# Batching the value matmuls of both attention branches by four, with new pacing costs and a new split of PSUM banks between scores and outputs

A Trainium2 kernel in Tile, reviewed for correctness before it was run.

## The reference

~~~python
import math
import jax, jax.numpy as jnp
from jax import lax
import numpy as np
D_MODEL = 1024
BATCH = 1
SEQ = 2048
DEPTH = 1
DEC_BATCH = 1
DEC_SEQ = 32
PAST_LEN = 2048
CHUNK = 64
N_META = 16
HEAD_DIM = 64
SB_HEADS = 8
FOX_HEADS = 8
SB_WIDTH = SB_HEADS * HEAD_DIM
FOX_WIDTH = FOX_HEADS * HEAD_DIM
MIX_WIDTH = SB_WIDTH + FOX_WIDTH
IN_WIDTH = 4 * SB_WIDTH + 4 * FOX_WIDTH + FOX_HEADS
Q_BLOCK = 128
EPS = 1e-6
kernel_name = 'hymba_stickbreak_fox_stream_step'
def rmsnorm(x, g):
    xf = x.astype(jnp.float32)
    y = xf * lax.rsqrt(jnp.mean(xf * xf, axis=-1, keepdims=True) + EPS)
    return (y * g.astype(jnp.float32)).astype(x.dtype)
def project(h, g_norm, w_in, b_f):
    B, T, _ = h.shape
    u = rmsnorm(h, g_norm) @ w_in
    s, f = SB_WIDTH, FOX_WIDTH
    qa, ka, va, ga, qb, kb, vb, gb, fl = jnp.split(
        u, [s, 2 * s, 3 * s, 4 * s, 4 * s + f, 4 * s + 2 * f, 4 * s + 3 * f, 4 * s + 4 * f], axis=-1)
    heads = lambda t, n: t.reshape(B, T, n, HEAD_DIM)
    logf = jax.nn.log_sigmoid(fl.astype(jnp.float32) + b_f.astype(jnp.float32))
    return (heads(qa, SB_HEADS), heads(ka, SB_HEADS), heads(va, SB_HEADS), ga,
            heads(qb, FOX_HEADS), heads(kb, FOX_HEADS), heads(vb, FOX_HEADS), gb, logf)
def combine(h, oa, ga, ob, gb, w_out):
    B, T, _ = h.shape
    mixed = jnp.concatenate([oa.reshape(B, T, SB_WIDTH) * jax.nn.silu(ga),
                             ob.reshape(B, T, FOX_WIDTH) * jax.nn.silu(gb)], axis=-1)
    return h + mixed @ w_out
def sb_block(q, k, v, q_start):
    Tq, Tk = q.shape[1], k.shape[1]
    z = jnp.einsum('bqhd,bkhd->bhqk', q, k).astype(jnp.float32) * (1.0 / math.sqrt(HEAD_DIM))
    t_idx = q_start + jnp.arange(Tq)[:, None]
    s_idx = jnp.arange(Tk)[None, :]
    before = s_idx < t_idx
    log_keep = jnp.where(before, jax.nn.log_sigmoid(-z), 0.0)
    later = lax.cumsum(log_keep, axis=3, reverse=True) - log_keep
    w = jnp.where(before, jnp.exp(jax.nn.log_sigmoid(z) + later), 0.0)
    return jnp.einsum('bhqk,bkhd->bqhd', w.astype(v.dtype), v)
def fox_block(q, k, v, c, q_start):
    Tq, Tk = q.shape[1], k.shape[1]
    logits = jnp.einsum('bqhd,bkhd->bhqk', q, k).astype(jnp.float32) * (1.0 / math.sqrt(HEAD_DIM))
    c_q = jnp.transpose(c[:, q_start:q_start + Tq], (0, 2, 1))
    c_k = jnp.transpose(c, (0, 2, 1))
    decay = c_q[:, :, :, None] - c_k[:, :, None, :]
    causal = jnp.arange(Tk)[None, :] <= (q_start + jnp.arange(Tq)[:, None])
    p = jax.nn.softmax(jnp.where(causal, logits + decay, -jnp.inf), axis=-1)
    return jnp.einsum('bhqk,bkhd->bqhd', p.astype(v.dtype), v)
def attend_prompt(qa, ka, va, qb, kb, vb, logf):
    L = qa.shape[1]
    c = jnp.cumsum(logf, axis=1)
    oa, ob = [], []
    for start in range(0, L, Q_BLOCK):
        end = min(start + Q_BLOCK, L)
        oa.append(sb_block(qa[:, start:end], ka[:, :end], va[:, :end], start))
        ob.append(fox_block(qb[:, start:end], kb[:, :end], vb[:, :end], c[:, :end], start))
    return jnp.concatenate(oa, axis=1), jnp.concatenate(ob, axis=1)
def attend_sample(qa, ka, va, qb, kb, vb, logf, ck_a, cv_a, ck_b, cv_b, clogf):
    P = ck_a.shape[1]
    ka_all = jnp.concatenate([ck_a.astype(ka.dtype), ka], axis=1)
    va_all = jnp.concatenate([cv_a.astype(va.dtype), va], axis=1)
    kb_all = jnp.concatenate([ck_b.astype(kb.dtype), kb], axis=1)
    vb_all = jnp.concatenate([cv_b.astype(vb.dtype), vb], axis=1)
    c = jnp.cumsum(jnp.concatenate([clogf.astype(jnp.float32), logf], axis=1), axis=1)
    return sb_block(qa, ka_all, va_all, P), fox_block(qb, kb_all, vb_all, c, P)
def setup_inputs(seed: int = 0) -> dict:
    key = jax.random.key(seed)
    ks = jax.random.split(key, 14)
    nrm = jax.random.normal
    return {
        'x_prompt': nrm(ks[0], (BATCH, SEQ, D_MODEL), jnp.float32),
        'x_sample': nrm(ks[1], (DEC_BATCH, DEC_SEQ, D_MODEL), jnp.float32),
        'cache_a_k': nrm(ks[2], (DEPTH, DEC_BATCH, PAST_LEN, SB_HEADS, HEAD_DIM), jnp.float32),
        'cache_a_v': nrm(ks[3], (DEPTH, DEC_BATCH, PAST_LEN, SB_HEADS, HEAD_DIM), jnp.float32),
        'cache_b_k': nrm(ks[4], (DEPTH, DEC_BATCH, PAST_LEN, FOX_HEADS, HEAD_DIM), jnp.float32),
        'cache_b_v': nrm(ks[5], (DEPTH, DEC_BATCH, PAST_LEN, FOX_HEADS, HEAD_DIM), jnp.float32),
        'cache_b_logf': jax.nn.log_sigmoid(3.0 + nrm(ks[6], (DEPTH, DEC_BATCH, PAST_LEN, FOX_HEADS), jnp.float32)),
        'meta_tokens': nrm(ks[7], (N_META, D_MODEL), jnp.float32),
        'norm_g': 1.0 + 0.1 * nrm(ks[8], (DEPTH, D_MODEL), jnp.float32),
        'w_in': nrm(ks[9], (DEPTH, D_MODEL, IN_WIDTH), jnp.float32) * D_MODEL ** -0.5,
        'b_f': 2.0 + 2.0 * jax.random.uniform(ks[10], (DEPTH, FOX_HEADS), jnp.float32),
        'w_out': nrm(ks[11], (DEPTH, MIX_WIDTH, D_MODEL), jnp.float32) * MIX_WIDTH ** -0.5,
        'final_g': 1.0 + 0.1 * nrm(ks[12], (D_MODEL,), jnp.float32),
    }
def reference(x_prompt, x_sample, cache_a_k, cache_a_v, cache_b_k, cache_b_v, cache_b_logf,
              meta_tokens, norm_g, w_in, b_f, w_out, final_g):
    B = x_prompt.shape[0]
    meta = jnp.broadcast_to(meta_tokens[None].astype(x_prompt.dtype), (B, N_META, D_MODEL))
    hp = jnp.concatenate([meta, x_prompt], axis=1)
    hs = x_sample
    pak, pav, pbk, pbv, pbl = [], [], [], [], []
    sak, sav, sbk, sbv, sbl = [], [], [], [], []
    for l in range(DEPTH):
        qa, ka, va, ga, qb, kb, vb, gb, lf = project(hp, norm_g[l], w_in[l], b_f[l])
        oa, ob = attend_prompt(qa, ka, va, qb, kb, vb, lf)
        hp = combine(hp, oa, ga, ob, gb, w_out[l])
        pak.append(ka); pav.append(va); pbk.append(kb); pbv.append(vb); pbl.append(lf)
        qa, ka, va, ga, qb, kb, vb, gb, lf = project(hs, norm_g[l], w_in[l], b_f[l])
        oa, ob = attend_sample(qa, ka, va, qb, kb, vb, lf, cache_a_k[l], cache_a_v[l],
                               cache_b_k[l], cache_b_v[l], cache_b_logf[l])
        hs = combine(hs, oa, ga, ob, gb, w_out[l])
        sak.append(ka); sav.append(va); sbk.append(kb); sbv.append(vb); sbl.append(lf)
    y_prompt = rmsnorm(hp, final_g)[:, N_META:]
    y_sample = rmsnorm(hs, final_g)
    return (y_prompt, y_sample,
            jnp.stack(pak), jnp.stack(pav), jnp.stack(pbk), jnp.stack(pbv), jnp.stack(pbl),
            jnp.stack(sak), jnp.stack(sav), jnp.stack(sbk), jnp.stack(sbv), jnp.stack(sbl))
_drawn_inputs = setup_inputs
def setup_inputs(seed=0):
    import zlib
    import numpy as np
    out = dict(_drawn_inputs(seed))
    spreads = {}
    factors = {'cache_a_k': 2.682, 'cache_b_logf': 23.356}
    for name, (base, spread) in spreads.items():
        noise = np.random.default_rng([zlib.crc32(name.encode()), seed]).standard_normal(out[name].shape)
        drawn = base * np.exp(spread * noise) if base else spread * noise
        out[name] = __import__('jax').numpy.asarray(drawn.astype(out[name].dtype))
    for name, factor in factors.items():
        out[name] = (out[name] * factor).astype(out[name].dtype)
    return out
~~~

## The kernel before

This version passed the check below.

Parts that the change does not touch are left out, as marked.

~~~python
from contextlib import ExitStack
import concourse.bass as bass
import concourse.tile as tile
from concourse import mybir
from concourse._compat import with_exitstack
F32 = mybir.dt.float32
F32R = mybir.dt.float32r
BF16 = mybir.dt.bfloat16
AF = mybir.ActivationFunctionType
ALU = mybir.AluOpType
AX = mybir.AxisListType
PSUM = bass.MemoryType.PSUM
DRAM = bass.MemoryType.DRAM
NX = 2048
NS = 32
NM = 16
TQ = NX + NS
T = NX + NS + NM
D = 1024
KT = 8
NB = 16
NT = 17
SEC = 512
XC = 262
X0 = 1
X1 = 5
XP = 2
MD = 1
ON_V = ('g0', 'g1')
SECS = 2048
EPS = 1e-6
NEG = -1e30
XQ = 260
XK = 262
CH_Q = [(c * XQ, min(XQ, TQ - c * XQ)) for c in range(-(-TQ // XQ))]
CH_K = [(c * XK, min(XK, T - c * XK)) for c in range(-(-T // XK))]
R0 = 1.0
N0 = 12
EP = 0
LD = 3
LM = 2
ES = 0
EC = 0
MP = 0
# ... lines 45 to 47 left out
SKEW = 1
FINE = ('k1', 'q1', 'k0')
NOP = 2
TF = 2
SH = {}
PIN = {'q1': ('DV', 'PE')}
Q0 = 112
Q1 = 4
HB = 0.5
MW = 2
NL = 2.5
NR = 5000.0
KX = 4
WARM = 40
CH_R = [(0, 384), (384, 384), (768, 384), (1152, 384), (1536, 560)]
CH_V = [(c * 256, 256) for c in range(7)] + [(1792, 304)]
# ... lines 64 to 68 left out
def trunk_step_kernel(ctx, tc, x_all, x_T, x_K, ca_kT, ca_v, cb_kT, cb_v, cb_lfT, norm_g, w_in, b_f, w_out,
# ... lines 70 to 83 left out
    dram = ctx.enter_context(tc.tile_pool(name="dram", bufs=1, space=DRAM))
    def scratch(name, shape, dt=F32R):
        return dram.tile(shape, dt, tag=name, name=name)
# ... lines 87 to 102 left out
    const = ctx.enter_context(tc.tile_pool(name="const", bufs=1))
    first_t = const.tile([128, 1], F32, name="first_t")
    nc.vector.memset(first_t, 1.0)
    nc.scalar.activation(first_t, first_t, AF.Sqrt)
    ones_r = const.tile([128, 128], F32R, name="ones_r")
    ones_t = f32(ones_r)
    nc.gpsimd.memset(ones_t, 1.0)
    fl = const.tile([128, NT, 8], F32, name="fl")
    nc.gpsimd.memset(fl, 0.0)
    ident = const.tile([128, 128], F32, name="ident")
    ident16 = const.tile([128, 128], BF16, name="ident16")
    b_bc = const.tile([128, 8], F32, name="b_bc")
    masks16 = const.tile([128, 512], BF16, name="masks16")
    nc.vector.memset(masks16, 1.0)
    mask16 = [masks16[:, 0:128], masks16[:, 128:256], masks16[:, 256:512]]
    smasks = const.tile([128, 2 * NS], BF16, name="smasks")
    smask = [smasks[:, 0:NS], smasks[:, NS:2 * NS]]
    pick = const.tile([8, 128], F32R, name="pick")
    ident_r = const.tile([128, 128], F32R, name="ident_r")
    rows6 = const.tile([70, 4], F32, name="rows6")
    g_col = const.tile([128, KT], F32, name="g_col")
    r_all = const.tile([128, NT], F32, name="r_all")
    nc.gpsimd.memset(r_all, 1.0)
    w_p = ctx.enter_context(tc.tile_pool(name="w_p", bufs=2))
    st_p = ctx.enter_context(tc.tile_pool(name="st_p", bufs=2))
    ps_a = ctx.enter_context(tc.tile_pool(name="ps_a", bufs=2, space=PSUM))
    ps_t = ctx.enter_context(tc.tile_pool(name="ps_t", bufs=2, space=PSUM))
# ... lines 130 to 147 left out
    def load_unit(src, cols, kt, nm, g=None, raw1=None):
        hi = w_p.tile([128, KT * 264], F32R, tag="whi", name=f"whi{nm}")
        lo = w_p.tile([128, KT * 264], F32R, tag="wlo", name=f"wlo{nm}")
        hi, lo = ([a[:, k * cols:(k + 1) * cols] for k in range(kt)] for a in (hi, lo))
        raw = {}
        def load(i):
            raw[i] = raw1 if i and raw1 is not None else w_p.tile([128, 4 * 264], F32, tag="wraw",
# ... lines 155 to 171 left out
        if nm[:2] in FINE:
            part = [[lambda i=i: load(i)] + [lambda: None] * NOP + [lambda i=i, k=k: split(i, (k, k + 1)) for k in (0, 2)]
                    for i in range(2)]
            return (hi, lo), part[0] + part[1]
        return (hi, lo), [lambda: load(0), lambda: split(0), lambda: load(1), lambda: split(1)]
    xq = []
    def xtick():
        if xq:
            f = xq.pop(0)
            if f:
                f()
# ... lines 183 to 187 left out
    class Units:
# ... lines 189 to 195 left out
        def tick(self):
# ... lines 197 to 200 left out
            if self.prep:
                self.prep.pop(0)()
            elif self.next and self.next.prep:
                self.next.prep.pop(0)()
        def ready(self):
            while self.prep:
                self.prep.pop(0)()
    def mm3(out, a_h, a_l, b_h, b_l, cost):
        n = len(a_h)
        for k in range(n):
            nc.tensor.matmul(out, a_h[k], b_h[k], start=(k == 0), stop=False)
            nc.tensor.matmul(out, a_h[k], b_l[k], start=False, stop=False)
            nc.tensor.matmul(out, a_l[k], b_h[k], start=False, stop=(k == n - 1))
            yield 3 * cost
    ks_ = range(KT)
    def late(gen, todo, ahead=None, tick=None):
        for i, c in enumerate(gen):
# ... lines 218 to 220 left out
            if i == 1:
                if todo:
                    todo.pop()()
                if ahead:
                    ahead()
    class SecT(Units):
# ... lines 227 to 239 left out
        def run(self):
# ... lines 241 to 253 left out
            for c, (a, n, us) in enumerate(seq):
# ... lines 255 to 262 left out
                for i, (p, b, m) in enumerate(order):
# ... lines 264 to 267 left out
                    ps = self.acc.tile([128, SEC], F32, tag="acc", name=f"psT{nm}_{b}_{p}")
                    hi, lo = self.un[p // 2]
                    pc = slice((p % 2) * 128, (p % 2) * 128 + 128)
                    yield from late(mm3(ps[:, :m], [hi[k][:, pc] for k in ks_], [lo[k][:, pc] for k in ks_],
                                        [xh(k, b, m) for k in ks_], [xl(k, b, m) for k in ks_], m / 2.4), todo,
                                    self.ahead and (lambda p=p, b=b, m=m: self.ahead(p, b, m)), self.tick)
                    def put(ps=ps, p=p, b=b, m=m, xr=xr, end=a + n if i + 1 == len(order) else 0):
                        self.evac(ps, p, b, m, xr(b, m))
                        self.upto = max(self.upto, end)
                    todo.append(put)
            if self.next:
                self.next.ready()
                self.next.prepare(1)
            todo.pop()()
    def stage(nm, dt=F32, tag=None):
        return st_p.tile([128, SEC + 4], dt, tag=tag, name=nm)
    def stage2(nm, n):
        t = st_p.tile([128, 2 * SEC], F32R, tag="hl", name=nm).rearrange("p (x n) -> p x n", x=2)
# ... lines 286 to 309 left out
    class SecV(Units):
# ... lines 311 to 340 left out
        def run(self):
# ... lines 342 to 350 left out
            for i, (a, n) in enumerate(chunks):
# ... lines 352 to 361 left out
                for j, (t, u) in enumerate(order):
# ... lines 363 to 369 left out
                    ps = self.acc.tile([128, SEC], F32, tag="acc", name=f"psv{s}{u}{t}")
                    yield from late(mm3(ps[:r, :c], [xh(k, t * 128, r) for k in ks_],
                                        [xl(k, t * 128, r) for k in ks_], hi, lo, c / 2.4), todo,
                                    None, self.tick)
                    todo.append(lambda ps=ps, u=u, t=t, r=r, c=c: self.evac(ps, u, t, r, c))
            if self.next:
                self.next.ready()
                self.next.prepare(1)
            todo.pop()()
            self.done = True
    og = []
# ... lines 381 to 395 left out
    def evac_g(s):
        def f(ps, p, a, n, xr):
# ... lines 398 to 404 left out
            nc.vector.tensor_tensor(sg, gf, sg, ALU.mult)
            o, rb = og.pop()
            nc.gpsimd.tensor_tensor(o, o, rb, ALU.mult)
            nc.vector.tensor_tensor(o, o, sg, ALU.mult)
            dma(m_s[1][:, p, a:a + n], o)
        return f
    def decay(past):
# ... lines 412 to 431 left out
        pt = ps_t.tile([128, SEC], F32, tag="pt", name="ptf_t")
        r = NS + NM
        nc.tensor.transpose(pt[:8, :r], fl[:r, NB, :], ident[:r, :r])
        tail = const.tile([8, r], F32, name="lf_tail")
# ... lines 436 to 459 left out
        def from_tok(t4):
            def f(n):
                pt = ps_t.tile([128, SEC], F32, tag="pt", name=f"ptf{t4}")
# ... lines 463 to 465 left out
            return f
        yield from run([(from_tok(4 * j), j * SEC, SEC) for j in range(4)] + [(lambda n: tail[:, NS:], TQ, NM)],
            put_p, "p", 1)
        yield 2
        yield from run([(lambda n: tail[:, :NS], 0, NS)] +
            [(lambda n, j=j: past[:, j * SEC:j * SEC + n], NS + j * SEC, SEC) for j in range(4)], put_s, "s", 1)
    def newton(a, rr, b, ss):
        nc.vector.tensor_scalar(a, ss, 1.0 / D, EPS, ALU.mult, ALU.add)
# ... lines 474 to 479 left out
    class Pace:
        def __init__(self, gen):
            self.gen, self.have, self.done, self.spent = gen, 0.0, False, 0.0
        def advance(self, cost):
            self.have -= cost
            while self.have < 0 and not self.done:
                try:
# ... lines 487 to 495 left out
    def halve(src, h, l, ks, eng=None):
        def part(k):
            nc.scalar.copy(h()[:, k], src()[:, k])
            sub(l()[:, k], src()[:, k], h()[:, k], eng)
        return [lambda k=k: part(k) for k in ks]
    def pairs(n, m):
        return [slice(k, k + m) for k in range(0, n, m)]
    def stream(nm, a, n):
# ... lines 504 to 506 left out
        def tile(tag, n, dt=F32R, w=KT * XC, bufs=2):
            if tag not in t:
                t[tag] = x_p.tile([128, w], dt, tag=tag, name=f"{tag}{nm}_{a}", bufs=bufs)
# ... lines 510 to 518 left out
        def load():
            raw()
            dma(t["xw"][:, :KT * n].rearrange("p (k t) -> p k t", k=KT), x_K[:, :, a:a + n])
            if nm[0] != "v":
                dma(rr()[:, :n], r_row[:, a:a + n].broadcast_to([128, n]))
        steps = halve(raw, lambda: part("xh"), lambda: part("xl"), pairs(KT, XP), eng)
        if n0 < n:
            steps += halve(lambda: raw(1), lambda: part("xh", 1), lambda: part("xl", 1), pairs(KT, KT), eng)
        splitting(load, steps)
        def at_(tag):
            return lambda k, c, m: (part(tag)[:, k, c - a:c - a + m] if c - a < n0 else
                                    part(tag, 1)[:, k, c - a - n0:c - a - n0 + m])
        return at_("xh"), at_("xl"), lambda c, m: rr()[:, c - a:c - a + m]
    def r2k(tag, nm, bufs=None):
        return at.tile([128, SEC], F32R, tag=tag, name=nm, bufs=bufs)
    def f2k(tag, nm, bufs=None):
        return at.tile([128, SEC], F32, tag=tag, name=nm, bufs=bufs)
    def wtile(nm):
        return at.tile([128, SEC + 1], F32, tag="w", name=nm, bufs=8)
    def two(nm):
        return at.tile([128, 2 * SEC + 2], F32, tag="mb", name=nm)
    def ptile(nm, n, r=128, dt=F32):
        return hp.tile([128, SEC + NM], dt, tag="k2", name=nm, bufs=6)[:r, :n]
    def kctile(nm):
        return hp.tile([128, SEC + NM], F32R, tag="kc", name=nm, bufs=5)
    def vctile(nm):
        return hp.tile([128, SEC], F32, tag="vc", name=nm, bufs=5)
    def qatile(nm):
        return hp.tile([128, SEC], F32R, tag="qa", name=nm)
    def q2tile(nm):
        return hp.tile([128, SEC], F32R, tag="q2", name=nm, bufs=4)
# ... lines 550 to 557 left out
    def meta_pv(po, vm, src):
        nc.scalar.copy(pm[0:NM, :], src)
        sub(pm[32:32 + NM, :], src, pm[0:NM, :])
        return lambda: nc.tensor.matmul(po, vm, pm, start=False, stop=True)
    def pv_half(po, side, v, p, n, first):
        nc.tensor.matmul(po[64 * side:64 * side + 64, :n], v, p[:, :n], start=first, stop=False)
    pair_v = {}
    class Head:
# ... lines 566 to 585 left out
        def chunk2(self, c):
            p, i, nm = self.p, self.i, self.nm
            k2 = hp.tile([70, SEC + NM], F32R, tag="k2", name=f"k2{nm}_{c}", bufs=6)
            dma(k2[:, :SEC], k_s[1][p][i, 64:134, c * SEC:c * SEC + SEC])
            dma(k2[:, SEC:], k_s[1][p][i, 64:134, TQ:T])
            self.k2.append(k2)
    def sb_row(ps, n, prev, pn, nm, more=0, w=None, share=0):
        mb = two(f"mb{nm}").rearrange("p (x n) -> p x n", x=2)
        nc.gpsimd.memset(mb[:, 0, 0:1], 1.0)
        nc.scalar.activation(mb[:, 0, 1:n + more + 1], ps, AF.Sigmoid, scale=-1.0)
        nc.scalar.activation(mb[:, 1, 1:n + more + 1], ps, AF.Sigmoid)
        w = wtile(f"w{nm}") if w is None else w
        init = ones_t[:, 0:1] if prev is None else prev[:, pn:pn + 1]
# ... lines 599 to 603 left out
        nc.gpsimd.tensor_tensor(w[:, :c], w[:, :c], mb[:, 1, 1:c + 1], ALU.mult)
        return w, mb[:, :, n + 1:n + more + 1]
    E0 = (nc.vector.tensor_copy, nc.gpsimd.tensor_copy, nc.scalar.copy)[EP]
    qz = []
    SLOT = (1, 0, 2, 3)
    class SbGroup:
# ... lines 610 to 612 left out
        def load(self):
# ... lines 614 to 618 left out
            self.sm = at.tile([128, 2, 4, NM + 1], F32, tag="smeta", name=f"sme{self.nm}")
            zero(self.sm[:, 0, :, 0:1])
            self.p0 = at.tile([128, 4, NM + 1], F32, tag="p0", name=f"p0{self.nm}", bufs=1)
# ... lines 622 to 630 left out
    class SbSet:
        def __init__(self, gr, kc):
            self.gr, self.kc, self.w, self.off, self.pvs = gr, kc, [], [], []
            self.na = 5 if kc == 3 else 4
            self.nb = self.na
        def a(self, b):
# ... lines 637 to 643 left out
            ps = ps_s.tile([128, SEC], F32, tag="s", name=f"s{nm}")
# ... lines 645 to 659 left out
        def meta_a(self):
            gr, nm = self.gr, self.gr.nm
            sm = gr.sm
            self.wm = wm = at.tile([128, 4, NM + 1], F32, tag="wm", name=f"wm{nm}", bufs=1)
# ... lines 664 to 667 left out
        def b(self, i):
            gr, kc = self.gr, self.kc
            if i == 4:
                return self.meta_b()
            j = 3 - i
            if kc == gr.g and i == 0:
                gr.po = ps_o.tile([128, SEC], F32, tag="po", name=f"po{gr.nm}")
            side, first = i % 2, kc == gr.g and i < 2
            nq = 4 if kc > gr.g else j + 1
            pt = ps_t.tile([128, SEC], F32, tag="pt", name=f"pt{gr.nm}_{kc}_{j}")
            for b in range(nq):
                c = j * 128 - self.off[b]
                nc.tensor.transpose(pt[:, b * 128:b * 128 + 128], self.w[b][:, c:c + 128], ident)
            n, pad = nq * 128, SEC if first else nq * 128
            wt = f2k("pth", f"pth{gr.nm}_{kc}_{j}", 4)
            nc.scalar.copy(wt[:, :n], pt[:, :n])
            if pad > n:
                zero(wt[:, n:pad])
            self.pvs.append((gr.po, side, gr.hd.v[kc][:, j, :], wt, pad, first))
            if side == 0:
                return None
            both, self.pvs = self.pvs, []
            return lambda: [pv_half(*x) for x in both]
        def meta_b(self):
            gr = self.gr
            pt = ps_t.tile([128, SEC], F32, tag="pt", name=f"pt{gr.nm}_m")
            for b in range(4):
                nc.tensor.transpose(pt[:NM, b * 128:b * 128 + 128], self.wm[:, SLOT[b], :NM], ident)
            pv = meta_pv(gr.po, gr.hd.vm, pt[:NM, :])
            pr, other = halves(gr.hd.h)
            def fin():
                pv()
                t = out_half(gr.po, pr, other, gr.nm)
                dma(o_s[0][gr.hd.p][pr, gr.g * SEC:gr.g * SEC + SEC], t[pr])
                gr.fin(gr)
            return fin
    NK = 256
    class Sample:
        def __init__(self, s, k4):
            self.s, self.k4, self.nm = s, k4, f"x{s}{k4}"
        def tile(self, tag, shape, dt=F32):
            return at.tile(shape, dt, tag=f"x{tag}", name=f"{tag}{self.nm}_{self.c}", bufs=1)
        def first(self):
# ... lines 711 to 713 left out
            for part in range(2):
                a = self.tile(f"qb{part}", [128, 2, 128], F32R)
# ... lines 716 to 723 left out
            self.kx, self.vx = self.tile("kx", [128, 2, 2, NK], F32R), self.tile("vx", [128, 2, 2, NK], F32R)
# ... lines 725 to 733 left out
            self.acc = self.tile("acc", [128, 64])
            zero(self.acc)
            self.st = self.tile("st", [128, 8])
            nc.gpsimd.memset(self.st[:, 0:1], -NEG if s else 1.0)
            zero(self.st[:, 2:3])
        def load(self, v, c):
            if c <= NX // NK:
                ks, r0 = (c - 1) * NK, self.k4 * 256
                if v:
                    self.vr = self.tile("vr", [128, 2, NK])
                    dma(self.vr, cache_v[self.s][ks:ks + NK, r0:r0 + 256].rearrange("(j p) c -> p j c", p=128))
                else:
                    self.kr = self.tile("kr", [128, 2, NK])
                    dma(self.kr, cache_kT[self.s][r0:r0 + 256, ks:ks + NK].rearrange("(a p) k -> p a k", p=128))
        def decays(self, n):
            if self.s == 1:
                self.dd = self.tile("pt", [128, 2, NK], F32R)
# ... lines 751 to 753 left out
        def convert(self, v, c, i):
            if not 0 < c <= NX // NK:
                return
            if i == 0:
                x = self.tile("vx" if v else "kx", [128, 2, 2, NK], F32R)
# ... lines 759 to 767 left out
        def scores(self, n):
            s, st, nm = self.s, self.st, f"{self.nm}_{self.c}"
            mask = self.c == 0
            ps = ps_s.tile([128, SEC], F32, tag="s", name=f"s{nm}")[:, :n]
# ... lines 772 to 781 left out
            w = self.w = self.tile("w", [128, NK + 1])
# ... lines 783 to 793 left out
        def turn(self, n):
            nm = f"{self.nm}_{self.c}"
            pt = ps_t.tile([128, SEC], F32, tag="pt", name=f"pt{nm}")
# ... lines 797 to 800 left out
            x = self.pt = self.tile("pt", [128, 2, NK], F32R)
            nc.scalar.copy(x[:r, 0, :n], pt[:r, :n])
            sub(x[:r, 1, :n], pt[:r, :n], x[:r, 0, :n])
        def values(self, n):
            nm, x, v, acc = f"{self.nm}_{self.c}", self.pt, self.vx, self.acc
            po = ps_t.tile([128, SEC], F32, tag="pt", name=f"po{nm}")[:, :NK]
# ... lines 807 to 821 left out
        def out(self):
# ... lines 823 to 828 left out
            pt = ps_t.tile([128, SEC], F32, tag="pt", name=f"pto{nm}")
            nc.tensor.transpose(pt[:64, :128], acc, ident)
            ot = self.tile("pt", [128, 2, NK], F32R).bitcast(F32)[:64, 0, :128].rearrange("p (h q) -> p h q", h=4)
# ... lines 832 to 857 left out
    def sb_main():
# ... lines 859 to 865 left out
        for h, hd in enumerate(heads):
            for g in range(4) if h < 7 else (3, 2, 1, 0):
                gr = SbGroup(hd, g)
                gr.fin = lambda o: finished(o)
                plan += [(st, gr) for st in gr.sets()]
        pre = {}
# ... lines 872 to 876 left out
        for j, o in enumerate(groups):
# ... lines 878 to 880 left out
            if h + 1 < 8:
                pre.setdefault(starts[o] + (1 if g else 0), []).append(lambda hd=heads[h + 1], c=g: hd.chunk(c))
        for f in pre.get(-1, []):
            f()
        yield 0.0, [], 1.0
        pend = []
        def finished(o):
            if o.hd.i == 1:
                done.append((o.hd.p, o.g))
        first_a = []
        for n, (st, _) in enumerate(plan):
            first_a += [(n, st, i) for i in range(max(st.na, st.nb))]
        second, t = [], 0
        def sample():
            for k4 in range(2):
                yield from Sample(0, k4).run()
                done.extend((2 * k4 + i, 4) for i in range(2))
        smp = sample()
        while t < len(first_a) or second:
            cost = 0.0
            if pend:
                pend.pop(0)()
                cost += 860
            if second and second[0][0] <= t:
                _, st, i = second.pop(0)
                f = st.b(i)
                if f:
                    pend.append(f)
                cost += 300
            if t < len(first_a):
                n, st, i = first_a[t]
                if i == 0 and st.kc == 0:
                    mark(f"s{st.gr.hd.h}")
                if i == 0:
                    for f in pre.get(n, []):
                        f()
                if i < st.na:
                    st.a(i)
                    cost += 450
                if i + 1 == st.na:
                    second += [(t + 1 + SKEW, st, k) for k in range(st.nb)]
            if t % KX == 2:
                next(smp, None)
            t += 1
            yield cost, [done.pop(0) for _ in range(len(done))], (len(first_a) - t) * 1316.0
        for f in pend:
            f()
        for _ in smp:
            pass
        yield 0.0, done, 1.0
    class FxGroup:
        def __init__(self, hd, g):
            self.hd, self.g, self.nm = hd, g, f"{hd.nm}_{g}"
            self.pvs = []
        def load_m(self):
            hd, gs = self.hd, slice(self.g * SEC, self.g * SEC + SEC)
# ... lines 937 to 939 left out
            self.mx = hp.tile([128, 4, 5], F32, tag="mx", name=f"mx{self.nm}")
# ... lines 941 to 945 left out
        def m_step(self, kc, b):
# ... lines 947 to 950 left out
            if diag and b == 0:
                ps = ps_t.tile([128, SEC], F32, tag="pt", name=f"psm{nm}")
# ... lines 953 to 958 left out
            ps = ps_t.tile([128, SEC], F32, tag="pt", name=f"sm{nm}_{kc}_{b}")
# ... lines 960 to 967 left out
        def m_end(self):
            pt = ps_t.tile([128, SEC], F32, tag="pt", name=f"ptm{self.nm}")
# ... lines 970 to 974 left out
        def s_step(self, kc, j):
            nm, g, hd = self.nm, self.g, self.hd
            js = slice(j * 128, j * 128 + 128)
            side = (j + 1) % 2
            n = SEC if kc > g or j > 1 else 256
            ps = ps_s.tile([128, SEC], F32, tag="s", name=f"s{nm}_{kc}_{j}")
            nc.tensor.matmul(ps[:, :n], hd.k[kc][:, js], self.qa[:, :n], start=True, stop=False)
            nc.tensor.matmul(ps[:, :n], hd.k2[kc][:, js], self.q2[0:70, :n], start=False, stop=kc != g)
            if kc == g:
                mw = 128 if j % 2 else 256
                nc.tensor.matmul(ps[:, j * 128:j * 128 + mw], ident16, mask16[2][:, :mw], start=False, stop=True)
            first = kc == g and j > 1
            pf = wtile(f"pf{nm}_{kc}_{j}")
            nc.scalar.activation(pf[:, :n], ps[:, :n], AF.Exp)
            if first and side == 0:
                self.po = ps_o.tile([128, SEC], F32, tag="po", name=f"po{nm}")
            elif first:
                self.acc = two(f"acc{nm}")[:, :SEC]
                nc.gpsimd.tensor_tensor(self.acc, self.pf[:, :SEC], pf[:, :SEC], ALU.add)
            else:
                nc.gpsimd.tensor_tensor(self.acc[:, :n], self.acc[:, :n], pf[:, :n], ALU.add)
            self.pf = pf
            self.pvs.append((self.po, side, hd.v[kc][:, j, :], pf, n, first))
            if side == 0:
                return None
            both, self.pvs = self.pvs, []
            return lambda: [pv_half(*x) for x in both] and None
        def meta(self):
            nm, hd = self.nm, self.hd
            ps = ps_s.tile([128, SEC], F32, tag="s", name=f"s{nm}_m")
            nc.tensor.matmul(ps[:NM], hd.k[self.g][:, SEC:], self.qa, start=True, stop=False)
            nc.tensor.matmul(ps[:NM], hd.k2[self.g][:, SEC:], self.q2[0:70], start=False, stop=True)
            pf = wtile(f"pf{nm}_m")
            nc.scalar.activation(pf[:NM, :SEC], ps[:NM], AF.Exp)
            pv = meta_pv(self.po, hd.vm, pf[:NM, :SEC])
            nc.gpsimd.tensor_tensor(self.acc[:NM, :SEC], self.acc[:NM, :SEC], pf[:NM, :SEC], ALU.add)
            pr, other = halves(hd.h)
            def fin():
                pv()
                t = out_half(self.po, pr, other, nm)
                dma(o_s[1][hd.p][pr, self.g * SEC:self.g * SEC + SEC], t[pr])
                return 1, split
            def split():
                dh, dl = r2k("pth", f"dh{nm}", 4), r2k("pth", f"dl{nm}", 4)
                nc.scalar.copy(dh, self.acc)
                sub(dl, self.acc, dh)
                return LD, lambda: total(dh, dl)
            def total(dh, dl):
                pd = ps_t.tile([128, SEC], F32, tag="pt", name=f"pd{nm}")
# ... lines 1024 to 1029 left out
    def fx_main():
# ... lines 1031 to 1056 left out
        LEAD = 20
        pend = []
        smp = (c for k4 in range(2) for c in Sample(1, k4).run())
        for n in range(-LEAD, len(ss) + 3):
            cost = 0.0
            if n < 0 and n % 4 == 0 and n > -20:
                heads[0].chunk(4 + n // 4)
# ... lines 1064 to 1066 left out
            if mi < len(ms) and is_s:
# ... lines 1068 to 1075 left out
                gr.m_step(kc, b)
                cost += 250
                if late_m and b == LM:
                    late_m()
# ... lines 1080 to 1086 left out
            if 0 <= n < len(ss):
                x = ss[n]
                if x[0] == "s":
# ... lines 1090 to 1093 left out
                            mark(f"f{gr.hd.h}")
                        if gi + 1 < len(groups):
                            groups[gi + 1].load_s()
                        assert gr.hd.h < 7 or v0.done
                        (heads + sb_heads)[gr.hd.h + 1].chunk(gr.g)
                        if gi + 1 == len(groups):
                            next(sb)
                    f = gr.s_step(kc, j)
                    if f:
                        pend.append((n + 2, f))
                    cost += 440
                else:
                    pend.append((n + 2, groups[x[1]].meta()))
                    cost += 440
            if n >= 0 and n % KX == 2:
                next(smp, None)
            while pend and pend[0][0] <= n:
                more = pend.pop(0)[1]()
                if more:
                    pend.append((n + more[0], more[1]))
                    pend.sort(key=lambda x: x[0])
                cost += 860
            yield cost
        for _ in smp:
            pass
        while pend:
            more = pend.pop(0)[1]()
            if more:
                pend.append((0, more[1]))
    def mix_a(p, a, n):
        o, gf = (f32(q2tile(f"{x}{p}_{a}"))[:, :n] for x in ("oa", "gfa"))
        dma(o, o_s[0][p][:, a:a + n])
        dma(gf, gf_s[p][:, a:a + n])
        yield 1
        (nc.gpsimd if MP else nc.vector).tensor_tensor(o, o, gf, ALU.mult)
        nc.scalar.activation(gf, gf, AF.Sigmoid)
        yield 1
        nc.vector.tensor_tensor(o, o, gf, ALU.mult)
        yield 1
        dma(m_s[0][:, p, a:a + n], o)
    def out_load(s, c):
# ... lines 1135 to 1139 left out
        if n < SEC:
            z = kctile(f"mx{s}_{a}") if s == 0 else ptile(f"mx{s}_{a}", SEC, dt=F32R)
            raw, h, l = (lambda i=i: by_k(z, i) for i in range(3))
        else:
            def tile(tag, dt=F32R, bufs=2):
                if tag not in t:
                    t[tag] = x_p.tile([128, KT * XC], dt, tag=tag, name=f"m{tag}{s}_{a}", bufs=bufs)
                return by_k(t[tag])
            raw, h, l = lambda: tile("xw", F32, 1), lambda: tile("xh"), lambda: tile("xl")
        splitting(lambda: dma(raw(), m_s[s][:, :, a:a + n]),
                  halve(lambda: f32(raw()), h, l, pairs(4, 4 if n < SEC else 1), None if MD else nc.gpsimd))
        def rows(x, t):
            return lambda: [x()[:, k, t:t + min(128, n - t)] for k in range(4)]
        return [(a + t, min(128, n - t), rows(h, t), rows(l, t)) for t in range(0, n, 128)]
    def out_b():
# ... lines 1155 to 1161 left out
        def evac(ps, a, r, us):
            y = ys.pop(0)
            nc.vector.tensor_tensor(y, ps[:r], y, ALU.add)
            dma(y1_s[a:a + r, us], y)
        seq = (0, 4, 1, 2, 3)
        loads = [out_load(1, 0)]
        for j, c in enumerate(seq):
            xflush()
            cur = loads.pop(0)
            order = [(b, u) for b in cur for u in range(2)]
            if j == 0:
# ... lines 1173 to 1180 left out
            for i, ((a, r, mh, ml), u) in enumerate(order):
# ... lines 1182 to 1186 left out
                ps = ps_a.tile([128, SEC], F32, tag="acc", name=f"psy{a}_{u}")
                yield from late(mm3(ps[:r], mh(), ml(), *un[u], 216), todo, lambda a=a, r=r, us=us: ahead(a, r, us),
                                ob.tick)
                todo.append(lambda ps=ps, a=a, r=r, us=us: evac(ps, a, r, us))
        oa.ready()
        oa.prepare(1)
        todo.pop()()
    class Last:
        ys, v, out, fg = {}, {}, [], None
# ... lines 1196 to 1201 left out
        def flush(self):
            while self.out:
                dma(*self.out.pop(0))
        def evac(self, ps, a, r, u):
            self.flush()
            y = self.ys[a, u]
            if u == 0:
                self.v[a] = at.tile([128, 6], F32, tag="rsl", name=f"rsl{a}", bufs=4)
# ... lines 1210 to 1218 left out
            for u in range(2):
                us = slice(u * SEC, u * SEC + SEC)
                y = self.ys.pop((a, u))
                nc.vector.scalar_tensor_tensor(out=y, in0=y, scalar=rr, in1=self.fg[:r, us],
                                               op0=ALU.mult, op1=ALU.mult)
                self.out.append((y_o[a:a + r, us], y))
        def chunk(self, c):
# ... lines 1226 to 1232 left out
            for i, ((a, r, mh, ml), u) in enumerate(order):
                if u and not self.fg:
                    oa.ready()
                    self.fg = w_p.tile([128, 4 * 264], F32, tag="wraw", name="fg", bufs=1)[:, :D]
                    dma(self.fg, final_g.unsqueeze(0).broadcast_to([128, D]))
                nxt = None
                if i + 1 < len(order):
                    (a1, r1, _, _), u1 = order[i + 1]
                    nxt = lambda a=a1, r=r1, u=u1: self.ahead(a, r, u)
                ps = ps_a.tile([128, SEC], F32, tag="acc", name=f"psl{a}_{u}")
                yield from late(mm3(ps[:r], mh(), ml(), *self.un[u], 216), todo, nxt, oa.tick)
                todo.append(lambda ps=ps, a=a, r=r, u=u: self.evac(ps, a, r, u))
            todo.pop()()
    k0 = SecT("k0", SEC, CH_K, stream, ps_a, evac_k(0))
    q0 = SecT("q0", 0, CH_Q, stream, ps_a, evac_q(0))
# ... lines 1248 to 1261 left out
    at_es, hp_es = ExitStack(), ExitStack()
    ctx.enter_context(at_es)
    ctx.enter_context(hp_es)
    with ExitStack() as es:
        ps_1 = es.enter_context(tc.tile_pool(name="ps_1", bufs=4, space=PSUM))
        xes = [ExitStack() for _ in CH_R]
        xres, xroot = [None] * len(CH_R), [None] * len(CH_R)
        for c in reversed(range(len(CH_R))):
            a, n = CH_R[c]
            pool = xes[c].enter_context(tc.tile_pool(name=f"xt{c}", bufs=1))
            xroot[c] = pool.tile([128, n], F32, name=f"xr{a}")
            xres[c] = (pool.tile([128, KT, n], F32R, name=f"xh{a}"), pool.tile([128, KT, n], F32R, name=f"xl{a}"))
# ... lines 1274 to 1278 left out
        n_p = n_es.enter_context(tc.tile_pool(name="n_p", bufs=2))
        def feed():
            todo = []
            for t in range(NT):
                r = rows_of(t)
                raw = n_p.tile([128, 4 * 264], F32, tag="raw", name=f"xraw{t}")[:, :KT * r]
# ... lines 1285 to 1298 left out
                out = n_p.tile([128, 128], F32, tag="ss", name=f"ss{t}", bufs=3)[:, :r]
                nc.gpsimd.tensor_tensor(out, sq[0][:, :r], sq[0][:, r:2 * r], ALU.add)
                yield HB
                if len(todo) > 1:
                    todo.pop(0)()
                def root(t=t, r=r, ss=out):
                    pt = ps_t.tile([128, SEC], F32, tag="pt", name=f"ptx{t}")
                    nc.tensor.matmul(pt[:r, 0:1], ss, ones_t[:, 0:1], start=True, stop=True)
                    v = n_p.tile([128, 2], F32, tag="rs", name=f"rs{t}")
# ... lines 1308 to 1313 left out
            pt = ps_t.tile([128, SEC], F32, tag="pt", name="ptr")
# ... lines 1315 to 1319 left out
        def resident(nm, a, n):
# ... lines 1321 to 1323 left out
            rr = xroot[c]
            return ((lambda k, b, m: h[:, k, b - o:b - o + m]), (lambda k, b, m: l[:, k, b - o:b - o + m]),
                    (lambda b, m: rr[:, b - o:b - o + m]))
        v1 = SecV(1, CH_R, resident, ps_1)
        k1 = SecT("k1", SECS + SEC, CH_R, resident, ps_1, evac_k(1), None, len(CH_R))
# ... lines 1329 to 1331 left out
        warm = ps_1.tile([128, SEC], F32, tag="acc", name="warm")
# ... lines 1333 to 1336 left out
        v1.raw1 = n_p.tile([128, 4 * 264], F32, tag="raw", name="raw1")
        v1.prepare(0)
        v1.prep.pop(0)()
        dma(g_col, norm_g)
        dma(ident, ident_c)
        v1.prep.pop(1)()
        next(ng)
        nc.vector.tensor_copy(ident16, ident)
# ... lines 1345 to 1356 left out
        past = d_es.enter_context(tc.tile_pool(name="d_p", bufs=1)).tile([8, NX], F32, name="past")
# ... lines 1358 to 1366 left out
        for i, c in enumerate(q1.run()):
            if i in (64, 80, 96, 127):
                xes[(64, 80, 96, 127).index(i)].close()
            if i == 80:
                hp = hp_es.enter_context(tc.tile_pool(name="hp", bufs=2, side="right", reuse_waits="tile"))
                vmz = [hp.tile([128, 128], F32R, name=f"vm{j}", bufs=1) for j in range(2)]
                nmz = [hp.tile([128, 70], F32R, name=f"nmz{j}", bufs=1) for j in range(2)]
                for z in vmz + nmz:
                    zero(z)
                for z in nmz:
                    nc.gpsimd.memset(f32(z[:, 64:66]), 1.0)
            if i == 84:
                next(fx)
            if i == 127:
                x_p = hp_es.enter_context(tc.tile_pool(name="x_p", bufs=2, side="right", reuse_waits="tile"))
            if i >= Q0 and (i - Q0) % Q1 == 0:
                next(fx)
        xes[4].close()
    ps_s = ctx.enter_context(tc.tile_pool(name="ps_s", bufs=2, space=PSUM))
    ps_o = ctx.enter_context(tc.tile_pool(name="ps_o", bufs=2, space=PSUM))
    at = at_es.enter_context(tc.tile_pool(name="at", bufs=2, reuse_waits="tile"))
    pm = at.tile([128, SEC], F32R, name="pm", bufs=1)
    zero(pm)
    last = Last()
    ready = []
    def filler():
        for sec in (k0, v0, q0, g0):
            yield from sec.run()
        ready.append(1)
        yield from g1.run()
        yield from out_b()
        last.setup()
    f2 = Pace(filler())
    for c in fx:
        f2.advance(c * R1)
    queue, loaded, mixed, mixes, parts = [], [], [], [], [0] * 5
    def ahead_last():
        room = 2 if f2.done else 1
        for g, q in queue:
# ... lines 1406 to 1408 left out
            if q not in loaded:
                loaded.append(q)
                next(q)
    def more(cost):
        f2.advance(cost)
        while f2.done and f2.have < 0 and queue:
            ahead_last()
            try:
                f2.have += next(queue[0][1])
            except StopIteration:
                queue.pop(0)
        if f2.done:
            f2.have = max(f2.have, 0.0)
    def mixing(step):
# ... lines 1423 to 1431 left out
        if ready and mixed and len(mixes) < 2 and mixed[0][0] <= step:
            _, p, g = mixed.pop(0)
            mixes.append([step + MW, g, mix_a(p, g * SEC, SEC if g < 4 else NS)])
            next(mixes[-1][2])
    inv = invert()
    step = 0
    for c, ev, ahead in sb:
# ... lines 1439 to 1442 left out
        mixing(step)
        more(c * (R0 if step < N0 else R2 if ahead > 88 * 1316.0 else R3))
    mark("end")
    f2.drain()
    while mixed or mixes or queue:
        step += 1
        mixing(step)
        more(2000.0)
    last.flush()
    mark("")
    edge = mybir.DependencyInfo(mybir.DependencyClass.NoSync, mybir.DependencyReason.DATA)
    ins = list(nc.cur_bb.bb.instructions)
    for (start, name), (stop, _) in zip(marks, marks[1:]):
        prev = {}
        for i in ins[start:stop]:
            e = str(i.engine).split(".")[-1][:2]
            if e in PIN.get(name, ()):
                if e in prev:
                    tc.add_manual_dep(i, prev[e].name, edge, reason="order")
                prev[e] = i
_OUTS = [(TQ, D), (SEC, T), (T, SEC), (SEC, T), (T, SEC), (T, 8)]
def kernel(x_prompt, x_sample, cache_a_k, cache_a_v, cache_b_k, cache_b_v, cache_b_logf,
# ... lines 1465 to 1479 left out
    ins = {
# ... lines 1481 to 1495 left out
        "smask_c": _np.tile(_np.concatenate([low[:NS, :NS], diag[:NS, :NS]], axis=1), (4, 1)),
# ... lines 1497 to 1501 left out
    for name, v in ins.items():
        v = _np.ascontiguousarray(v)
        arrays[f"in_{name}_dram"] = v
        args.append(nc.dram_tensor(f"in_{name}_dram", v.shape, _mybir.dt.from_np(v.dtype), kind="ExternalInput").ap())
    for i, shape in enumerate(_OUTS):
        args.append(nc.dram_tensor(f"out_{i}_dram", shape, F32, kind="ExternalOutput").ap())
# ... lines 1508 to 1522 left out
~~~

## The change

Each key chunk's four probability-times-value matmuls are issued as one run instead of two pairs, in both the stick-breaking and the forgetting branch, so TensorE switches between scores and values less often. The pacing costs follow: a run of four counts 1720 and every other deferred step 430. Because output accumulation is now touched less often, one PSUM bank moves from `ps_o` to `ps_s`, so three score tiles can be in flight.

~~~diff
--- before.py
+++ after.py
@@ -683,12 +683,12 @@
             nc.scalar.copy(wt[:, :n], pt[:, :n])
             if pad > n:
                 zero(wt[:, n:pad])
             self.pvs.append((gr.po, side, gr.hd.v[kc][:, j, :], wt, pad, first))
-            if side == 0:
-                return None
-            both, self.pvs = self.pvs, []
-            return lambda: [pv_half(*x) for x in both]
+            def four_pv():
+                for x in self.pvs:
+                    pv_half(*x)
+            return four_pv if i == 3 else None
         def meta_b(self):
             gr = self.gr
             pt = ps_t.tile([128, SEC], F32, tag="pt", name=f"pt{gr.nm}_m")
             for b in range(4):
@@ -898,10 +898,11 @@
         smp = sample()
         while t < len(first_a) or second:
             cost = 0.0
             if pend:
-                pend.pop(0)()
-                cost += 860
+                f = pend.pop(0)
+                f()
+                cost += 1720 if f.__name__ == "four_pv" else 430
             if second and second[0][0] <= t:
                 _, st, i = second.pop(0)
                 f = st.b(i)
                 if f:
@@ -994,12 +995,15 @@
             else:
                 nc.gpsimd.tensor_tensor(self.acc[:, :n], self.acc[:, :n], pf[:, :n], ALU.add)
             self.pf = pf
             self.pvs.append((self.po, side, hd.v[kc][:, j, :], pf, n, first))
-            if side == 0:
+            if j:
                 return None
-            both, self.pvs = self.pvs, []
-            return lambda: [pv_half(*x) for x in both] and None
+            four, self.pvs = self.pvs, []
+            def four_pv():
+                for x in four:
+                    pv_half(*x)
+            return four_pv
         def meta(self):
             nm, hd = self.nm, self.hd
             ps = ps_s.tile([128, SEC], F32, tag="s", name=f"s{nm}_m")
             nc.tensor.matmul(ps[:NM], hd.k[self.g][:, SEC:], self.qa, start=True, stop=False)
@@ -1107,13 +1111,14 @@
                     cost += 440
             if n >= 0 and n % KX == 2:
                 next(smp, None)
             while pend and pend[0][0] <= n:
-                more = pend.pop(0)[1]()
+                f = pend.pop(0)[1]
+                more = f()
                 if more:
                     pend.append((n + more[0], more[1]))
                     pend.sort(key=lambda x: x[0])
-                cost += 860
+                cost += 1720 if f.__name__ == "four_pv" else 430
             yield cost
         for _ in smp:
             pass
         while pend:
@@ -1381,10 +1386,10 @@
                 x_p = hp_es.enter_context(tc.tile_pool(name="x_p", bufs=2, side="right", reuse_waits="tile"))
             if i >= Q0 and (i - Q0) % Q1 == 0:
                 next(fx)
         xes[4].close()
-    ps_s = ctx.enter_context(tc.tile_pool(name="ps_s", bufs=2, space=PSUM))
-    ps_o = ctx.enter_context(tc.tile_pool(name="ps_o", bufs=2, space=PSUM))
+    ps_s = ctx.enter_context(tc.tile_pool(name="ps_s", bufs=3, space=PSUM))
+    ps_o = ctx.enter_context(tc.tile_pool(name="ps_o", bufs=1, space=PSUM))
     at = at_es.enter_context(tc.tile_pool(name="at", bufs=2, reuse_waits="tile"))
     pm = at.tile([128, SEC], F32R, name="pm", bufs=1)
     zero(pm)
     last = Last()
~~~

## The check

The check is the build for the chip, then a run in the instruction-level simulator with its race detector on. The run must end, and the outputs must be finite and agree with the reference within bounds. The ways it can end:

A. it passes
B. a data race: two accesses to the same memory (SBUF, PSUM or DRAM) that nothing orders, a PSUM bank conflict among them
C. a semaphore race: a wait that different increments can meet, or an increment or clear that is not ordered with a wait and can change what the wait sees
D. deadlock or hang: instructions wait on each other for ever, whether the build finds the cycle, the simulator stops, or the run times out
E. NaN or inf turns up in an output or on the way
F. wrong values: finite, but they differ from the reference by more than the check allows
G. a read of memory that was never written or still holds another tile's data, or an access out of bounds
H. the build refuses the kernel: no space, an operand or instruction that the hardware rules do not allow, or a check of the builder such as low-precision accumulation
I. the chip stops the program with an error

## The review, before the run

**Closure in `SbSet.b` (checked closely).** `four_pv` reads `self.pvs` when it is called, and the list is no longer cleared. Each `SbSet` appears once in `plan` and appends exactly four entries, for i = 0..3. It returns the closure only at i == 3, and `meta_b` (i == 4) returns before any append. Each tuple already holds its own `gr.po`. The closure therefore issues four matmuls, once.

**`pth` slots (4).** All four transposed tiles of a set now stay live together.
- `b(3)` at trip T appends the closure.
- Trip T+1 pops `pend` before it calls `st.b`, so `four_pv` is emitted before any later `pth` write.
- The next set's first `scalar.copy(wt...)` waits only for a matmul emitted earlier, so there is no cycle.
- `dh`/`dl` use the same tag in the forgetting branch, where no `wt` is live. That branch drains `pend` before the other's steps begin.

**`w` slots (8), forgetting branch.** If j = 0 falls at step n, the run is emitted at n+2, after that trip's own score step. Live `pf` tiles are four plus those of n+1 and n+2, which makes six. The meta tile is one of those two. This fits.

**`ps_o` with one bank.**
- Forgetting branch: last j = 0 at n, meta at n+1, `fin` at n+3. The next group's steps are n+2..n+5, so its first write to `po` is at n+7, after `out_half` has been emitted. `tile()` at n+2 takes no slot.
- Stick-breaking branch: `four_pv` at T+1, `fin` at T+2. The next group's `four_pv` comes no earlier than T+6.
- The new `po` waits for the release of the old one, so no bank conflict arises. `Sample.values` takes its `po` from `ps_t`.

**Bank count.** 2 (`ps_a`) + 2 (`ps_t`) + 3 + 1 = 8, and `ps_1` is closed first. The eight banks are exactly used.

**Accumulation flags.** The order stays side 0, 1, 0, 1, and the first two matmuls carry `start=first` over all 512 columns. The Trainium skill's PSUM page says a starting matmul clears bits per bank and 32-partition quadrant. The sides are partitions 0–63 and 64–127, so neither clears the other. `meta_pv` with `stop=True` still follows. Summation order, and hence the numbers, do not change.

**`if j: return None`.** For kc == g, the `po` allocation at j = 3 and the use of `self.pf` at j = 2 force j = 3 first and j = 2 second. The old flush on side 1 fits the order 3, 2, 1, 0 here and elsewhere, so j == 0 likely closes each four.

**Value chunks.** The last reader of a chunk is emitted at the same trip as before. Only the first pair moved later, so `vc` recycling is unaffected.

**`f.__name__`.** `four_pv`, `fin`, `split` and lambdas all have it. The forgetting branch's `four_pv` returns None, so `if more` stays false.

**Pacing: the place that deserves the least trust.** `fin`, `split` and `total` fall from 860 to 430, while a chunk's value cost stays 1720.
- Visible costs per forgetting head were about 44·440 + 20·860 + 12·860 + 40·250 ≈ 56.9k. They become about 51.7k, or 9% less filler.
- `assert gr.hd.h < 7 or v0.done` needs `k0` and `v0`, about 84k + 87k = 171k, within seven heads. That was 398k·R1 and is now 362k·R1, so the assert fails only for R1 below about 0.47.
- `q0` adds 83k and should be largely written when the stick-breaking branch and its sample start. Complete by then means 254k out of about 414k, an R1 of about 0.61.
- R1 is not shown. `g1` must not run before the forgetting outputs exist, which caps R1 near 0.7, and the old version had to finish much the same work. A tuned value probably still clears the new bound.
- A slower filler is otherwise safe: `ready` gates the mixing and `f2.drain()` finishes the rest.

Chances: A 80, B 2, C 1, D 4, E 1, F 2, G 5, H 5, I 0.

Forecast: A

## The result

The version passed the check.

## An earlier try

An earlier version of this change produced NaN or inf:

~~~text
NonfiniteError: rd_s_87 has 16640 nan elements, 100%
~~~

From that version to this one:

~~~diff
--- before.py
+++ after.py
@@ -678,19 +678,22 @@
             for b in range(nq):
                 c = j * 128 - self.off[b]
                 nc.tensor.transpose(pt[:, b * 128:b * 128 + 128], self.w[b][:, c:c + 128], ident)
             n, pad = nq * 128, SEC if first else nq * 128
             wt = f2k("pth", f"pth{gr.nm}_{kc}_{j}", 4)
             nc.scalar.copy(wt[:, :n], pt[:, :n])
             if pad > n:
                 zero(wt[:, n:pad])
             self.pvs.append((gr.po, side, gr.hd.v[kc][:, j, :], wt, pad, first))
-            return (lambda: [pv_half(*x) for x in self.pvs]) if i == 3 else None
+            def four_pv():
+                for x in self.pvs:
+                    pv_half(*x)
+            return four_pv if i == 3 else None
         def meta_b(self):
             gr = self.gr
             pt = ps_t.tile([128, SEC], F32, tag="pt", name=f"pt{gr.nm}_m")
             for b in range(4):
                 nc.tensor.transpose(pt[:NM, b * 128:b * 128 + 128], self.wm[:, SLOT[b], :NM], ident)
             pv = meta_pv(gr.po, gr.hd.vm, pt[:NM, :])
             pr, other = halves(gr.hd.h)
             def fin():
                 pv()
@@ -890,20 +893,21 @@
         second, t = [], 0
         def sample():
             for k4 in range(2):
                 yield from Sample(0, k4).run()
                 done.extend((2 * k4 + i, 4) for i in range(2))
         smp = sample()
         while t < len(first_a) or second:
             cost = 0.0
             if pend:
-                pend.pop(0)()
-                cost += 1720
+                f = pend.pop(0)
+                f()
+                cost += 1720 if f.__name__ == "four_pv" else 430
             if second and second[0][0] <= t:
                 _, st, i = second.pop(0)
                 f = st.b(i)
                 if f:
                     pend.append(f)
                 cost += 300
             if t < len(first_a):
                 n, st, i = first_a[t]
                 if i == 0 and st.kc == 0:
@@ -989,19 +993,22 @@
                 self.acc = two(f"acc{nm}")[:, :SEC]
                 nc.gpsimd.tensor_tensor(self.acc, self.pf[:, :SEC], pf[:, :SEC], ALU.add)
             else:
                 nc.gpsimd.tensor_tensor(self.acc[:, :n], self.acc[:, :n], pf[:, :n], ALU.add)
             self.pf = pf
             self.pvs.append((self.po, side, hd.v[kc][:, j, :], pf, n, first))
             if j:
                 return None
             four, self.pvs = self.pvs, []
-            return lambda: [pv_half(*x) for x in four] and None
+            def four_pv():
+                for x in four:
+                    pv_half(*x)
+            return four_pv
         def meta(self):
             nm, hd = self.nm, self.hd
             ps = ps_s.tile([128, SEC], F32, tag="s", name=f"s{nm}_m")
             nc.tensor.matmul(ps[:NM], hd.k[self.g][:, SEC:], self.qa, start=True, stop=False)
             nc.tensor.matmul(ps[:NM], hd.k2[self.g][:, SEC:], self.q2[0:70], start=False, stop=True)
             pf = wtile(f"pf{nm}_m")
             nc.scalar.activation(pf[:NM, :SEC], ps[:NM], AF.Exp)
             pv = meta_pv(self.po, hd.vm, pf[:NM, :SEC])
             nc.gpsimd.tensor_tensor(self.acc[:NM, :SEC], self.acc[:NM, :SEC], pf[:NM, :SEC], ALU.add)
@@ -1099,23 +1106,24 @@
                     if f:
                         pend.append((n + 2, f))
                     cost += 440
                 else:
                     pend.append((n + 2, groups[x[1]].meta()))
                     cost += 440
             if n >= 0 and n % KX == 2:
                 next(smp, None)
             while pend and pend[0][0] <= n:
-                more = pend.pop(0)[1]()
+                f = pend.pop(0)[1]
+                more = f()
                 if more:
                     pend.append((n + more[0], more[1]))
                     pend.sort(key=lambda x: x[0])
-                cost += 1720
+                cost += 1720 if f.__name__ == "four_pv" else 430
             yield cost
         for _ in smp:
             pass
         while pend:
             more = pend.pop(0)[1]()
             if more:
                 pend.append((0, more[1]))
     def mix_a(p, a, n):
         o, gf = (f32(q2tile(f"{x}{p}_{a}"))[:, :n] for x in ("oa", "gfa"))
~~~

## Which parts matter

Each of these was run through the same check:

- the change without its part at lines 687 to 690 (from `if side == 0:`) of the kernel before: passed the check
- the change without its part at lines 902 to 903 (from `pend.pop(0)()`) of the kernel before: passed the check
- the change without its part at lines 1385 to 1386 (from `ps_s = ctx.enter_context(tc.tile_pool(name="ps_s", bufs=2, space=PSUM)`) of the kernel before: passed the check

## Why

**What the earlier try decides.** It failed with `rd_s_87 has 16640 nan elements, 100%`. The diff to this version swaps lambdas for named functions that issue the same matmuls in the same order, and both forms leave `more` false. What really changes is the cost: then `cost += 1720` for every deferred step, now `cost += 1720 if f.__name__ == "four_pv" else 430`.

Cost decides how much of `filler()` is emitted beside the attention steps, because `f2.advance(c * R1)` spends it. Visible costs per forgetting head, with 10 chunks, 4 groups and `fin`, `split` and `total` per group:
- kernel before: 44·440 + 40·250 + 32·860 = 56.9k;
- earlier try: 29.4k + 22·1720 = 67.2k;
- this version: 29.4k + 10·1720 + 12·430 = 51.7k.

The earlier try drove the filler 18% faster than the passing kernel. This one drives it 9% slower. A chunk's values cost 1720 in both passing versions, as two steps of 860 or one run.

**The likely reader.** 16640 is 64·260, which fits a read of one chunk of `XQ` columns broadcast to 64 partitions. In `filler`, `g1` follows `k0`, `v0`, `q0` and `g0`, and its evacuation takes `o, rb = og.pop()`. `inv = invert()` is created only after the loop `for c in fx:`. If `g1` is emitted inside that loop, it reads reciprocals that no earlier instruction wrote, which fits 100% NaN. Tile orders accesses as the code emits them, so no wait can repair this. The bodies of `invert` and of the loads into `og` are left out, so this is an inference.

**The slow side.** The assert `assert gr.hd.h < 7 or v0.done` needs about 171k of filler in seven heads, 362k·`R1`. The four sections before `g1` cost about 337k. If `g1` ran early at 538k·`R1` and not at 455k·`R1`, `R1` lies near 0.63 to 0.74. Seven heads then give at least 227k. Eight give at most about 306k, short of `g1`.

**PSUM banks.** `ps_a` 2, `ps_t` 2, `ps_s` 3 and `ps_o` 1 make eight. With the old 2 and 2 split the kernel also passed, so the new split is not needed for correctness. One output bank suffices because the old `po` is read out before the next group's run is emitted. In the stick-breaking branch the run is at T+1, `fin` at T+2 and the next run no earlier than T+6. In the forgetting branch `fin` comes at n+3 and the next run at n+7, if `meta` directly follows its group. That list's construction is left out. A next run emitted before `fin` would wait for a slot whose reader comes later in the code (not run).

**Accumulation.** Sides still alternate 0, 1, 0, 1, and only the first two matmuls of a group are called with `first` true. Each side covers two whole quadrants, so by the Trainium skill's PSUM page one start cannot clear the other side's bits. Starting all four would lose the first pair's sums (not run).

**The closures.** In `SbSet.b` the list holds four entries when `four_pv` runs, once per set. The four `pth` slots hold exactly these tiles. The old pairs there also passed, and so did the old flat 860 in that branch; both make that branch's filler slower.

**Not settled.** No run reverts the forgetting branch's grouping or pacing alone, or splits the earlier try's pacing between the two loops. `R1` is not shown.

## On a chip

The simulator's pass does not show that the fixed costs 1720 and 430 match TensorE's real time, so any gain in speed is open; nothing shown measures it. The two output sides share one bank in different quadrants, which the Trainium skill's PSUM page allows for different column tiles at the same time, but no chip run of this kernel is shown.

## The review in hindsight

The forecast was right. The deciding step was to name pacing as "the place that deserves the least trust" and to count both versions: 56.9k against 51.7k per head, so the filler only slows. The closure, slot and bank counts removed the other suspicions, and the runs with parts left out agree with them.

The review also wrote that "g1 must not run before the forgetting outputs exist, which caps R1 near 0.7". That is the limit the earlier try most likely broke.

Spending its numbers on the slow side was right, since this version slows the filler; the weakness is that it stated no lower bound for `R1`. It closed with "A tuned value probably still clears the new bound", which is a guess: the old version's pass of the assert gives an `R1` of at least about 0.43 (171k over 398k), short of the 0.47 that the new one needs, and a bound above that comes from the earlier try, if its cause is as inferred. The neighbouring failure was on the fast side and appeared as NaN, and this version moves away from it.

## What to carry to other kernels

When cost numbers decide where a generator emits its instructions, treat them as part of correctness. The earlier try and this version issue the same matmuls, and they differ in effect only in what each deferred step is charged. When steps are merged, re-add the total charged per loop and compare it with the version that passed, in both directions: too fast can place a reader before its writer, too slow can leave needed work unemitted. When a PSUM pool shrinks, count trips from the last read of the old tile to the first write of the next.
